# A change to a kernel

A Trainium2 kernel in raw Bass. Each change is traced through the code before it is run; then its result is given, and at the end why.

## The inputs

From the reference program:

~~~python
D_MODEL = 1024
BATCH = 1
SEQ = 256
DEPTH = 4
CTX_LEN = 256
GRID_W = 64
N_MIXERS = 3
EPS = 1e-6
NA_HEADS = 16
NA_HEAD_DIM = D_MODEL // NA_HEADS
NA_KH = 8
NA_KW = 16
NA_SCALE = NA_HEAD_DIM ** -0.5
RET_HEADS = 4
RET_QK_DIM = D_MODEL // RET_HEADS
RET_V_DIM = 2 * D_MODEL // RET_HEADS
RET_CHUNK = 128
ROPE_BASE = 10000.0
CONV_WIDTH = 31
FFN_HIDDEN = 2816
FFN_CONV_WIDTH = 3
N_NA_LAYERS = (DEPTH + 2) // 3
N_RET_LAYERS = (DEPTH + 1) // 3
N_CONV_LAYERS = DEPTH // 3
kernel_name = 'hybrid_na_retnet_conformer_dit'
F32 = jnp.float32
_drawn_inputs = setup_inputs
def setup_inputs(seed: int = 0) -> dict:
    key = jax.random.key(seed)
    ks = iter(jax.random.split(key, 48))
    D = D_MODEL
    def nrm(shape, scale):
        return jax.random.normal(next(ks), shape, F32) * scale
    base_logit = jnp.log(jnp.power(2.0, 5.0 + jnp.arange(RET_HEADS, dtype=F32)) - 1.0)
    return {
        'x': nrm((BATCH, SEQ, D), 1.0),
        'c': nrm((BATCH, D), 1.0),
        'ctx': nrm((BATCH, CTX_LEN, D), 1.0),
        'c_ctx': nrm((D,), 1.0),
        'ada_w': nrm((DEPTH, D, 6 * D), D ** -0.5),
        'ada_b': nrm((DEPTH, 6 * D), 0.02),
        'norm_mix': 1.0 + nrm((DEPTH, D), 0.1),
        'norm_ffn': 1.0 + nrm((DEPTH, D), 0.1),
        'na_w_qkv': nrm((N_NA_LAYERS, D, 3 * D), D ** -0.5),
        'na_w_o': nrm((N_NA_LAYERS, D, D), D ** -0.5),
        'na_q_gain': 1.0 + nrm((N_NA_LAYERS, NA_HEAD_DIM), 0.1),
        'na_k_gain': 1.0 + nrm((N_NA_LAYERS, NA_HEAD_DIM), 0.1),
        'na_rpb': nrm((N_NA_LAYERS, NA_HEADS, 2 * NA_KH - 1, 2 * NA_KW - 1), 0.1),
        'ret_w_q': nrm((N_RET_LAYERS, D, RET_HEADS * RET_QK_DIM), D ** -0.5),
        'ret_w_k': nrm((N_RET_LAYERS, D, RET_HEADS * RET_QK_DIM), D ** -0.5),
        'ret_w_v': nrm((N_RET_LAYERS, D, RET_HEADS * RET_V_DIM), D ** -0.5),
        'ret_w_g': nrm((N_RET_LAYERS, D, RET_HEADS * RET_V_DIM), D ** -0.5),
        'ret_w_o': nrm((N_RET_LAYERS, RET_HEADS * RET_V_DIM, D), (RET_HEADS * RET_V_DIM) ** -0.5),
        'ret_gn_gain': 1.0 + nrm((N_RET_LAYERS, RET_HEADS * RET_V_DIM), 0.1),
        'ret_decay_logit': base_logit + nrm((N_RET_LAYERS, 2, RET_HEADS), 0.1),
        'cv_w_pw1': nrm((N_CONV_LAYERS, D, 2 * D), D ** -0.5),
        'cv_b_pw1': nrm((N_CONV_LAYERS, 2 * D), 0.02),
        'cv_w_dw': nrm((N_CONV_LAYERS, CONV_WIDTH, D), CONV_WIDTH ** -0.5),
        'cv_b_dw': nrm((N_CONV_LAYERS, D), 0.02),
        'cv_ln_g': 1.0 + nrm((N_CONV_LAYERS, D), 0.1),
        'cv_ln_b': nrm((N_CONV_LAYERS, D), 0.02),
        'cv_w_pw2': nrm((N_CONV_LAYERS, D, D), D ** -0.5),
        'cv_b_pw2': nrm((N_CONV_LAYERS, D), 0.02),
        'ffn_w_up': nrm((DEPTH, D, 2 * FFN_HIDDEN), D ** -0.5),
        'ffn_w_dw': nrm((DEPTH, FFN_CONV_WIDTH, FFN_HIDDEN), FFN_CONV_WIDTH ** -0.5),
        'ffn_b_dw': nrm((DEPTH, FFN_HIDDEN), 0.02),
        'ffn_w_down': nrm((DEPTH, FFN_HIDDEN, D), FFN_HIDDEN ** -0.5),
    }
def setup_inputs(seed=0):
    import zlib
    import numpy as np
    out = dict(_drawn_inputs(seed))
    spreads = {}
    factors = {'na_q_gain': 4.091,
     'na_k_gain': 4.361,
     'na_rpb': 8.0,
     'cv_b_pw1': 8.0,
     'cv_b_dw': 8.0,
     'cv_ln_b': 8.0,
     'cv_b_pw2': 6.909,
     'ffn_b_dw': 3.375}
    for name, (base, spread) in spreads.items():
        noise = np.random.default_rng([zlib.crc32(name.encode()), seed]).standard_normal(out[name].shape)
        drawn = base * np.exp(spread * noise) if base else spread * noise
        out[name] = __import__('jax').numpy.asarray(drawn.astype(out[name].dtype))
    for name, factor in factors.items():
        out[name] = (out[name] * factor).astype(out[name].dtype)
    return out
~~~

## The kernel

This version passes the check below. Parts that the changes do not touch are left out, as marked.

~~~python
from contextlib import ExitStack
import numpy as np
import concourse.bass as bass
from concourse import mybir
F32 = mybir.dt.float32
F32R = mybir.dt.float32r
ALU = mybir.AluOpType
ACT = mybir.ActivationFunctionType
AX = mybir.AxisListType.X
P = 128
D = 1024
C = D // P
CTX = 256
SEQ = 256
T = CTX + SEQ
TB = T // P
# ... lines 17 to 19 left out
ALL = slice(0, T)
CT = slice(0, CTX)
XT = slice(CTX, T)
NA_HEADS = 16
NA_HD = D // NA_HEADS
# ... lines 25 to 41 left out
FC = FFN_H // P
DOWN = (8, 8, 6)
SLOTS = 4
# ... lines 45 to 50 left out
ADA_QK = 4
# ... lines 52 to 55 left out
IN_V = 4
OUT_SPLITS = ((17, 19, 21), (13, 14, 15))
IN_HEADS = 0
IN_O = (0, 1, 3, 4)
# ... lines 60 to 65 stand in the diff
        self.first, self.per, self.i = first, per, i
        self.slot = first % SLOTS
        self.n = first + per * i
        self.lap = first // SLOTS + (per // SLOTS) * i
    def ahead(self, k):
        return Step(self.first + k, self.per, self.i)
def plan():
    group, tile, ready, cond = 0, 0, 0, 0
    layers = []
    for layer in range(DEPTH):
        p = {"mix": group, "mix_tile": tile, "mix_ready": ready}
        ready += 2 * C
        if layer % 3 == 0:
            p["v"] = group + 16
            p["o"] = p["v"] + 8
            p["o_ready"] = ready
            ready += C if layer == DEPTH - 1 else 2 * C
            group, tile = p["o"] + 8, tile + 32
        elif layer % 3 == 1:
            p["v"] = group + 16
            p["g"] = p["v"] + 16
            p["o"] = p["g"] + 16
            group, tile = p["o"] + 16, tile + 56
        else:
            p["o"] = group + 2 * C
            p["o_ready"] = ready
            ready += C
            group, tile = p["o"] + 8, tile + 24
# ... lines 94 to 101 left out
        p["up"] = group
# ... lines 103 to 105 left out
        group, tile = p["down"] + C * len(DOWN), tile + 2 * FC + C
        p["end"] = group
        layers.append(p)
    return layers, group
class Heads:
    def __init__(self, layer):
        self.last = layer == DEPTH - 1
        self.blocks = (2, 3) if self.last else (0, 1, 2, 3)
        self.units = [(i, par, b) for i in range(C) for b in self.blocks for par in range(2)]
        self.n = len(self.units)
# ... lines 116 to 122 stand in the diff
    def group(self, n):
# ... lines 124 to 134 stand in the diff
        return sum(b < 2 for _, _, b in self.units[:n + 1])
def bodies(engine, count, unroll=False):
    if unroll:
        yield from range(count)
# ... lines 139 to 146 left out
def build(nc, x, ada, weights, ada_in, ada_bias, gain, na_gain, rpb, na_mask, rope, decay, dist, gn_gain,
# ... lines 148 to 150 left out
    with ctx:
# ... lines 152 to 155 left out
        X = sb("X", [P, C, T])
# ... lines 157 to 191 left out
        peak = sb("peak", [P, 4])
# ... lines 193 to 213 left out
        Ohi, Olo = Out[:, 0:C, :], Out[:, C:2 * C, :]
        QK, V, rel_flat, wide_pT = region(
# ... lines 216 to 236 left out
        prob = ring + [root[:, :], total[:, :]]
# ... lines 238 to 243 left out
        bank = [ctx.enter_context(nc.psum_tensor(f"bank{b}", [P, 512], F32)) for b in range(8)]
# ... lines 245 to 247 left out
        v_made = sem("v_made")
# ... lines 249 to 263 left out
        tile_free = sem("tile_free")
# ... lines 265 to 288 left out
        h_ready = sem("h_ready")
# ... lines 290 to 358 left out
        FREE0 = 4
# ... lines 360 to 404 left out
        def _(sp):
# ... lines 406 to 426 left out
            for layer, p in enumerate(layers):
# ... lines 428 to 431 left out
                done = SLOTS * (ADA_QK - 1) if layer == 0 else 0
# ... lines 433 to 440 left out
        def _(pool):
# ... lines 442 to 464 left out
            def pairs_staged(layer):
# ... lines 466 to 470 left out
                for half in range(2):
                    if half:
                        pool.wait_ge(rel_ready, 2 * j + 1)
                    for par in range(2):
                        for a in range(6):
# ... lines 476 to 478 left out
                            g.dma_start(dst[64 * par:64 * par + 64, :, a, :], src).then_inc(rel_loaded, 16)
# ... lines 480 to 506 left out
            for layer, p in enumerate(layers):
# ... lines 508 to 510 left out
                    out_tile = p["mix_tile"] + 24
                elif layer % 3 == 1:
                    def add(dst, a0, b0):
                        return g.tensor_tensor(dst, decay_t[:, 0, a0:a0 + CTX], decay_t[:, 1, b0:b0 + CTX], ALU.add)
                    for h in range(RET_HEADS):
# ... lines 516 to 521 left out
                        for b, (left, right) in enumerate((((P, 3 * P), (3 * P, P)), ((0, 2 * P), (2 * P, 0)),
# ... lines 523 to 525 left out
                            add(A[h % 2][b][:, CT], *left).then_inc(mask_made, 1)
                            add(A[h % 2][b][:, XT], *right).then_inc(mask_made, 1)
                    pool.wait_ge(ret_out, 3 * RET_HEADS)
                    out_tile = p["mix_tile"] + 48
                else:
                    pool.wait_ge(norm_summed, upto(r, XT))
                    for t in (U, Uhi, Ulo):
                        g.memset(t[:, :, :, 0:CONV_PAD].bitcast(F32), 0.0).then_inc(pads_cleared, 1)
                        g.memset(t[:, :, :, CTX + CONV_PAD:].bitcast(F32), 0.0).then_inc(pads_cleared, 1)
# ... lines 535 to 550 left out
                    out_tile = p["mix_tile"] + 16
# ... lines 552 to 559 left out
        def _(pe):
# ... lines 561 to 568 left out
            def three_moving(dst, st, w, hi, lo, start, stop):
                t.matmul(dst, hi, Whi[:, st.slot, w], start=start, stop=False)
                t.matmul(dst, lo, Whi[:, st.slot, w], start=False, stop=False)
                return t.matmul(dst, hi, Wlo[:, st.slot, w], start=False, stop=stop)
            def tile(index, static, groups, hi, lo, tok, ready=None):
                pe.wait_ge(tile_free, index + 1)
# ... lines 575 to 584 left out
            def two_tiles(index, steps, tok, ready):
                pe.wait_ge(tile_free, index + 2)
                pe.wait_ge(lo_split, steps[1].n + 1)
                for k in range(C):
                    pe.wait_ge(h_ready, ready + k + 1)
# ... lines 590 to 594 left out
            def three_tiles(index, steps, ready, r):
# ... lines 596 to 600 left out
                pe.wait_ge(tile_free, index + 2)
                pe.wait_ge(lo_split, steps[1].n + 1)
                for k in range(C):
                    pe.wait_ge(h_ready, ready + k + 1)
# ... lines 605 to 611 left out
                pe.wait_ge(tile_free, index + 3)
                pe.wait_ge(lo_split, steps[2].n + 1)
                third(CT)
                for k in range(C):
                    pe.wait_ge(h_ready, ready + C + k + 1)
# ... lines 617 to 622 left out
            def last_halves(index, tiles, groups, hi, lo, r):
                for m in tiles:
                    pe.wait_ge(tile_free, index + m + 1)
# ... lines 626 to 633 left out
                done = 0
                for m in tiles:
                    k = 0
                    for st, n in groups[m]:
                        for q in range(n):
# ... lines 639 to 644 left out
                            k, done = k + 1, done + 1
# ... lines 646 to 660 left out
            def norm_sum(r, tok):
                pe.wait_ge(sum_step, sum_first(r + 1) - (2 if tok == CT and HALVED[r] == 2 else 0))
# ... lines 663 to 671 left out
            def first_norm_sum():
                for n, (done, c) in enumerate(((first_added, 3), (first_added_too, 7))):
                    pe.wait_ge(done, 3)
# ... lines 675 to 688 left out
            def first_tile(step, m, chunks):
                pe.wait_ge(lo_split, step.n + 1)
                for k in chunks:
                    pe.wait_ge(h_ready, 2 * k + 2)
# ... lines 693 to 696 left out
            def first_tiles(p, steps):
                pe.wait_ge(tile_free, p["mix_tile"] + 4)
# ... lines 699 to 717 left out
            def tokens_major(first, count, tile0):
                for i, peeled_off in peeled(pe, count // 2):
                    for y in range(2):
                        for b in range(TB):
                            if not peeled_off:
                                pe.wait_ge(tile_free, tile0 + b + 1 + TB * (y - 1) + 2 * TB * i)
                            elif V_BANKS[y][b] < 4:
                                pe.wait_ge(tile_free, tile0 + V_BANKS[y][b] + 1)
                        for quarter in range(4):
                            st = Step(first + 4 * y + quarter, 8, i)
                            pe.wait_ge(lo_split, st.n + 1)
                            for q in range(2):
                                k = 2 * quarter + q
                                for b in range(TB):
                                    tk = slice(P * b, P * b + P)
                                    last = three_moving(bank[V_BANKS[y][b]][:, :], st, slice(512 * q, 512 * q + 512),
                                                        Hhi[:, k, tk], Hlo[:, k, tk], k == 0, k == C - 1)
# ... lines 735 to 742 stand in the diff
                    for q in range(2):
# ... lines 744 to 750 stand in the diff
                j = layer // 3
                last_layer = layer == DEPTH - 1
                qk0 = 2 * C * j
                def head_sum(k_static, k, tok):
# ... lines 755 to 757 left out
                for nth, tok in ((0, ALL), (1, XT if last_layer else ALL)):
                    for i, first in ((0, True), (1, False)) if layer == 0 else peeled(pe, 2):
# ... lines 760 to 770 left out
                        elif together:
                            three_tiles(p["mix_tile"], steps[:3], p["mix_ready"], 2 * layer)
                        for m in range(4 if together and layer == 0 else 0, 4):
                            k = 8 * nth + m + 4 * i
                            if not (together and m < 3):
                                tile(p["mix_tile"] + k, m, [(steps[m], C)], Hhi, Hlo, tok)
# ... lines 777 to 784 left out
                    pe.wait_ge(mod_ready, 4 * ADA_FIRST)
                values_early(p["v"], p["mix_tile"] + 16)
                h = Heads(layer)
                v0 = (TB + 2) * j
                def late_values(n):
                    b, k = divmod(n, C)
                    st = Step(p["v"] + 4 + k // 2)
                    if b == 0:
                        pe.wait_ge(lo_split, st.n + 1)
                    elif k == 0:
                        pe.wait_ge(v_made, v0 + 2 + b)
                    tk = slice(P * b, P * b + P)
                    last = three_moving(bank[7][:, :], st, slice(512 * (k % 2), 512 * (k % 2) + 512),
                                        Hhi[:, k, tk], Hlo[:, k, tk], k == 0, k == C - 1)
# ... lines 799 to 802 left out
                def scores(n):
                    i, par, b = h.units[n]
                    keys = CT if b < 2 else ALL
# ... lines 806 to 812 stand in the diff
                        pe.wait_ge(narrow_copied, h.narrow(n))
                    else:
                        pe.wait_ge(wide_copied, h.wide(n))
                def turn(n):
                    i, par, b = h.units[n]
# ... lines 818 to 823 left out
                    for kb in range(2 if b < 2 else TB):
                        last = t.transpose(bank[4 + n % 2][:, P * kb:P * kb + P], prob[n % 6][:, P * kb:P * kb + P],
                                           ident[:, :])
                    last.then_inc(p_turned, 1)
                def attend(n):
# ... lines 829 to 849 stand in the diff
                    items = h.items(s)
                    for n in items[:1]:
                        late_values(n)
# ... lines 853 to 857 left out
                    if 2 * s - 7 in h.ends:
                        attend(2 * s - 7)
                tok = XT if last_layer else ALL
                pe.wait_ge(h_ready, p["o_ready"] + (C if last_layer else 2 * C))
                groups = [[(Step(p["o"] + m), C)] for m in range(C)]
                for m in range(C if last_layer else C - 2):
                    tile(p["mix_tile"] + 24 + m, m, groups[m], Ohi, Olo, tok)
                if not last_layer:
                    last_halves(p["mix_tile"] + 28, (2, 3), groups[4:], Ohi, Olo, 1)
            def retention(p):
                for i, first in peeled(pe, 4):
                    if first:
                        three_tiles(p["mix_tile"], [Step(p["mix"] + m) for m in range(3)], p["mix_ready"], 2)
                    for m in range(3 if first else 0, 4):
                        tile(p["mix_tile"] + m + 4 * i, m, [(Step(p["mix"] + m, 4, i), C)], Hhi, Hlo, ALL)
                tokens_major(p["v"], 4, p["mix_tile"] + 16)
                pe.wait_ge(rope_step, 17)
                def scores(h):
                    for kb in range(TB):
                        if h and kb < 3:
                            pe.wait_ge(weighted, 3 * (h - 1) + kb + 1)
                        elif h == 0 and kb in (0, 2):
                            pe.wait_ge(tile_free, FREE0 + p["mix_tile"] + (28 if kb == 0 else 29))
                        dst = bank[kb][:, :] if kb < 2 else bank[2][:, CTX * (kb - 2):CTX * (kb - 1)]
# ... lines 882 to 886 left out
                def mix_values(h):
                    for kb in range(TB):
                        pe.wait_ge(score_lo, 3 * h + min(kb, 2) + 1)
                        for b in range(0 if kb < 2 else 2, TB):
                            if h and kb == 0:
                                pe.wait_ge(gn_done, TB * (h - 1) + b + 1)
                            if h == 0 and kb == 0 and b == 0:
                                pe.wait_ge(tile_free, FREE0 + p["mix_tile"] + 32)
# ... lines 895 to 910 left out
                            tile(p["mix_tile"] + 32 + m, m, [(Step(p["g"] + m), C)], Hhi, Hlo, ALL)
                    mix_values(h)
                tile(p["mix_tile"] + 34, 2, [(Step(p["g"] + 2), C)], Hhi, Hlo, ALL)
# ... lines 914 to 922 left out
                        tile(p["mix_tile"] + 32 + m + 4 * i, m, [(Step(p["g"] + m, 4, i), C)], Hhi, Hlo, ALL)
                groups = [[(Step(p["o"] + 2 * m), 8), (Step(p["o"] + 2 * m + 1), 8)] for m in range(C)]
                for m in range(C - 1):
                    tile(p["mix_tile"] + 48 + m, m, groups[m], Yhi, Ylo, ALL,
                         (tile_free, FREE0 + p["mix_tile"] + 32) if m == 0 else None)
                last_halves(p["mix_tile"] + 52, (3,), groups[4:], Yhi, Ylo, 3)
            def conv(p):
# ... lines 930 to 932 left out
                        three_tiles(p["mix_tile"], steps + [steps[1].ahead(1)], p["mix_ready"], 4)
                    else:
                        for m in range(1 if c == 1 else 0, 2):
                            tile(p["mix_tile"] + 2 * c + m, 2 * c + m, [(steps[m], C)], Hhi, Hlo, ALL)
# ... lines 937 to 976 left out
                for n, (done, count, part) in enumerate(((ln_added, 3, total), (ln_added_too, 2, root),
                                                         (ln_square, C, LN_SQUARES[C - 1]))):
                    pe.wait_ge(done, count)
# ... lines 980 to 990 left out
                        two_tiles(p["mix_tile"] + 16, [Step(p["o"] + m) for m in range(2)], ALL, p["o_ready"])
                    for m in range(2 if first else 0, 4 if first else 2):
                        tile(p["mix_tile"] + 16 + m + 4 * i, m, groups[m if first else 4 + m], Hhi, Hlo, ALL)
                last_halves(p["mix_tile"] + 20, (2, 3), groups[4:], Hhi, Hlo, 5)
# ... lines 995 to 1044 left out
        def _(act):
            a = nc.scalar
            def split_group(st):
                act.wait_ge(raw_loaded[st.slot], 16 * (st.lap + 1))
                a.activation(Whi[:, st.slot, :], raw[:, st.slot, :], ACT.Copy).then_inc(hi_split, 1)
# ... lines 1050 to 1056 left out
            def sum_products(n, per=0, i=0):
# ... lines 1058 to 1060 left out
                a.activation(w, w, ACT.Copy, accum_out=cond_sum[:, n % COND_SLOTS, 0:1]).then_inc(cond_summed, 1)
# ... lines 1062 to 1068 left out
            def square_last(r, tok):
                if tok == CT:
                    act.wait_ge(ctx_added, ctx_first(r + 1))
                else:
                    act.wait_ge(tile_free, FREE0 + residual_end(r))
                a.activation(last_square[:, tok], X[:, C - 1, tok], ACT.Square).then_inc(last_squared, streams(tok))
            def root_of_norm(r, tok):
                act.wait_ge(norm_summed, upto(r, tok))
                cols = slice(2 * token_blocks(tok)[0], 2 * token_blocks(tok)[-1] + 2)
                a.activation(token_root[:, cols], bank[4][:, cols], ACT.Sqrt, bias=eps[:, :], scale=1.0 / D)\
                    .then_inc(norm_root, streams(tok))
            def high(r, half, first, end):
                k0 = 2 * C * r + (C * half if r < 2 * DEPTH - 1 else 0)
                hs = XT if half else CT
                for c in range(first, end):
                    act.wait_ge(norm_scaled, k0 + c + 1)
                    a.activation(Hhi[:, c, hs], ring[c % 4][:, hs], ACT.Identity,
                                 bias=mod[:, r // 2 % 2, 3 * C * (r % 2) + c, half:half + 1]).then_inc(h_hi, 1)
            def norm_apply(r, following):
# ... lines 1088 to 1094 left out
                square_last(r, CT)
                root_of_norm(r, CT)
# ... lines 1097 to 1105 left out
            def na(layer, p):
# ... lines 1107 to 1109 left out
                def root_of(k_static, k, tok):
                    act.wait_ge(qk_summed, qk0 + k + 1)
                    a.activation(na_root[:, k_static % 4, tok], bank[4 + k_static % 2][:, tok], ACT.Sqrt,
                                 bias=eps[:, :], scale=1.0 / NA_HD).then_inc(qk_root, 1)
# ... lines 1114 to 1120 stand in the diff
                    else:
                        act.wait_ge(v_block, (TB - 1) * j + b + 1)
                    a.activation(V[:, b, 512:1024], bank[7][:, :], ACT.Copy).then_inc(v_made, 1)
                if layer:
# ... lines 1125 to 1136 left out
                        root_of(3, 8 * nth + 3 + 4 * i, tok)
                if layer == 0:
                    act.wait_ge(ada_used, ADA_QK)
                    for n in range(COND_SLOTS):
# ... lines 1141 to 1151 stand in the diff
                    reload(3, p["cond_end"])
                h = Heads(layer)
                def copy_turned(n):
                    i, par, b = h.units[n]
# ... lines 1156 to 1159 left out
                    a.activation(wide_pT[:, h.parity(i), par, :, P * (b - 2):P * (b - 1)],
                                 bank[4 + n % 2][:, :].rearrange("p (k q) -> p k q", q=P), ACT.Copy)\
                        .then_inc(wide_copied, 1)
                def exponentials(n):
                    i, par, b = h.units[n]
                    keys = CT if b < 2 else ALL
# ... lines 1166 to 1177 stand in the diff
                        evict_late(h.block_after(s))
                    for n in (2 * s, 2 * s + 1):
                        if n < h.n:
                            exponentials(n)
                        if 0 <= n - 6 < h.n and h.units[n - 6][2] >= 2:
                            copy_turned(n - 6)
                    if 2 * s - 9 in h.ends:
# ... lines 1185 to 1193 left out
            def retention(p):
# ... lines 1195 to 1198 left out
                a.activation(small[:, 1, :], small[:, 0, :], ACT.Exp, scale=-1.0).then_inc(lg_step, 1)
                act.wait_ge(lg_step, 3)
                a.activation(small[:, 2, :], small[:, 1, :], ACT.Ln, bias=1.0).then_inc(lg_step, 1)
# ... lines 1202 to 1204 left out
                for i in bodies(act, 2):
                    for y in range(2):
                        for quarter in range(4):
                            split(Step(p["v"] + 4 * y + quarter, 8, i))
                        act.wait_ge(weights_used, Step(p["v"] + 4 * y + 3, 8, i).n + 1)
                        for b in range(TB):
                            a.activation(Vhi[:, b, bass.ts(2 * i + y, 512)], bank[V_BANKS[y][b]][:, :], ACT.Copy)\
                                .then_inc(ret_v_hi, 1)
                act.wait_ge(lg_step, 6)
                def decays(h):
                    act.wait_ge(dist_loaded, 16 * (h + 1))
                    for way in range(2):
                        lg = log_gamma[:, RET_HEADS * way + h:RET_HEADS * way + h + 1]
                        a.activation(decay_t[:, way, :], decay_t[:, way, :], ACT.Exp, scale=lg).then_inc(decayed, 1)
                def high_scores(h):
                    act.wait_ge(ret_scored, 3 * h + 3)
                    for b in range(3):
                        act.wait_ge(weighted, 3 * h + b + 1)
                        a.activation(Ahi[h][b], A[h % 2][b], ACT.Copy).then_inc(score_hi, 1)
                decays(0)
                high_scores(0)
                for h in range(RET_HEADS):
# ... lines 1227 to 1233 left out
                    a.activation(sd4[:, :], mv[:, :, 1], ACT.Sqrt, bias=eps[:, :]).then_inc(gn_root, 1)
                    if h == 2:
                        split(Step(p["g"]))
                for c in range(RET_VC):
                    act.wait_ge(gn_turned, c + 1)
                    a.activation(OT[:, c, :], bank[4 + c % 4][:, :], ACT.Copy).then_inc(ot_copied, 1)
                a.preload_act_table(ACT.Silu)
                for i, first in peeled(act, 4):
                    for m in range(4):
# ... lines 1243 to 1248 left out
                        a.activation(Yhi[:, m + 4 * i, :], ring[m], ACT.Copy).then_inc(y_hi, 1)
# ... lines 1250 to 1252 left out
            def conv(p):
# ... lines 1254 to 1264 left out
                a.activation(w_hi[:, :, :], cvf[:, :, pe_first:pe_first + PE_TAPS], ACT.Copy).then_inc(filter_split, 1)
                act.wait_ge(filter_split, 2)
                for c in range(C):
# ... lines 1268 to 1270 left out
                    a.activation(glu_s[:, k, :], bank[2 * k + 1][:, :], ACT.Sigmoid,
                                 bias=cvb[:, 1, c:c + 1]).then_inc(glu_sigmoid, 1)
                    if c == 0:
                        split(steps[0])
                    act.wait_ge(tile_free, FREE0 + p["mix_tile"] + 2 * c + 1)
# ... lines 1276 to 1279 left out
                    a.activation(Uhi[:, k, :, CONV_PAD:CONV_PAD + CTX], U[:, k, :, CONV_PAD:CONV_PAD + CTX],
                                 ACT.Copy).then_inc(u_hi, 1)
# ... lines 1282 to 1313 left out
                for c in range(C):
# ... lines 1315 to 1318 left out
                    a.activation(Hhi[:, c, :], hb[:, c % 2, :], ACT.Copy).then_inc(h_hi, 1)
# ... lines 1320 to 1322 left out
            def ffn(layer, p):
# ... lines 1324 to 1329 left out
                for i in bodies(act, FC // 2):
                    for m in range(4):
                        split(Step(p["up"] + m, 4, i))
                        k = m // 2
                        act.wait_ge(tile_free, FREE0 + p["up_tile"] + m + 1 + 4 * i)
                        if m % 2 == 0:
                            a.activation(cv[:, k, tok], cv[:, k, tok], ACT.Gelu_apprx_tanh).then_inc(gelu_done, 1)
                        else:
                            a.activation(Ghi[:, k + 2 * i, tok], cv[:, k, tok], ACT.Copy).then_inc(g_hi, 1)
# ... lines 1339 to 1369 left out
            for c in range(C):
                for half, hs in halves(ALL):
                    act.wait_ge(norm_scaled, 2 * c + half + 1)
                    a.activation(Hhi[:, c, hs], ring[(2 * c + half) % 4][:, hs], ACT.Identity,
                                 bias=mod[:, 0, c, half:half + 1]).then_inc(h_hi, 1)
# ... lines 1375 to 1388 left out
        def _(dve):
# ... lines 1390 to 1429 left out
            def ada_store(index, piece=None):
# ... lines 1431 to 1433 left out
                v.tensor_reduce(ada_sum[:, :, :], strips, axis=AX, op=ALU.add).then_inc(strips_added, 1)
# ... lines 1435 to 1456 left out
            def normed_chunks(r, half, first, end):
                layer, part = r // 2, r % 2
                hs = XT if half else CT
                ready = layers[layer]["ffn_ready" if part else "mix_ready"]
                ready += C * half if r < 2 * DEPTH - 1 else 0
                def low(c):
                    dve.wait_ge(h_hi, ready + c + 1)
                    v.scalar_tensor_tensor(Hlo[:, c, hs], ring[c % 4][:, hs],
                                           mod[:, layer % 2, 3 * C * part + c, half:half + 1],
                                           Hhi[:, c, hs].bitcast(F32), ALU.add, ALU.subtract).then_inc(h_ready, 1)
                if first == 0:
                    dve.wait_ge(norm_rstd, upto(r, XT if half else CT))
                for c in range(first, end):
                    if c >= 4:
                        dve.wait_ge(h_ready, ready + c - 3)
                    v.scalar_tensor_tensor(ring[c % 4][:, hs], X[:, c, hs], scale[:, part, c, half:half + 1],
                                           spread_bank(r, hs)[:, hs], ALU.mult, ALU.mult).then_inc(norm_scaled, 1)
# ... lines 1474 to 1485 left out
            def first_scale(half, done):
                at = slice(4 * half, 4 * half + 4)
                dve.wait_ge(mod_ready, 8 * (half + 1))
                v.scalar_tensor_tensor(scale[:, 0, at, :], mod[:, 0, C + 4 * half:C + 4 * half + 4, :], 1.0,
                                       gains[:, 0, 0, at].unsqueeze(2).to_broadcast([P, 4, 2]),
                                       ALU.add, ALU.mult).then_inc(done, 1)
                dve.wait_ge(done, 1)
            def first_chunks(first, end, splits):
                def low(n):
                    c, half = divmod(n, 2)
                    hs = XT if half else CT
                    dve.wait_ge(h_hi, n + 1)
                    v.scalar_tensor_tensor(Hlo[:, c, hs], ring[n % 4][:, hs], mod[:, 0, c, half:half + 1],
                                           Hhi[:, c, hs].bitcast(F32), ALU.add, ALU.subtract).then_inc(h_ready, 1)
                for c in range(first, end):
                    for half, hs in halves(ALL):
                        n = 2 * c + half
                        if n >= 4:
                            dve.wait_ge(h_ready, n - 3)
                        v.scalar_tensor_tensor(ring[n % 4][:, hs], X[:, c, hs], scale[:, 0, c, half:half + 1],
                                               spread_bank(0, ALL)[:, hs], ALU.mult, ALU.mult).then_inc(norm_scaled, 1)
# ... lines 1507 to 1511 left out
            def norm_halves(r, tiles, add_half, following):
# ... lines 1513 to 1526 left out
                add_half(tiles[-1], bank[6], 1, XT, tile_free)
# ... lines 1528 to 1532 left out
            def add_half(layer, part):
                def add(m, src, half, hs, done):
                    v.scalar_tensor_tensor(X[:, m, hs], src[:, hs], mod[:, layer % 2, C * (3 * part + 2) + m, half:half + 1],
                                           X[:, m, hs], ALU.mult, ALU.add).then_inc(done, 1)
                return add
            def residual(layer, part, src, m, tok):
                for half, hs in halves(tok):
                    gate = mod[:, layer % 2, bass.ds(C * (3 * part + 2) + m, 1), half]
                    last = v.scalar_tensor_tensor(X[:, m, hs], src[:, hs], gate, X[:, m, hs], ALU.mult, ALU.add)
                last.then_inc(tile_free, 1)
            def projected(layer, part, first, stride, tok, hosted, end=0):
# ... lines 1544 to 1558 left out
                    cond_flush(end)
                if whole < C:
                    for q in range(stride * (C - whole) - 2):
                        split(Step(first + stride * whole + q))
# ... lines 1563 to 1577 stand in the diff
                last_layer = layer == DEPTH - 1
                qk0 = 2 * C * j
                for nth, tok in ((0, ALL), (1, XT if last_layer else ALL)):
                    part = 1 - nth
                    def normed(m, k, i, tok):
# ... lines 1583 to 1585 left out
                        v.scalar_tensor_tensor(QK[:, C * part + m + 4 * i, tok], bank[m][:, tok],
                                               qk_gain[:, j, part:part + 1],
                                               na_root[:, m, tok], ALU.mult, ALU.mult).then_inc(tile_free, 1)
# ... lines 1589 to 1602 left out
                v.memset(rel_flat[:, 0:CTX], 0.0).then_inc(biased, 1)
# ... lines 1604 to 1606 left out
                def peaks(n):
                    i, par, b = h.units[n]
                    keys = CT if b < 2 else ALL
                    dve.wait_ge(scored, h.u0 + n + 1)
                    if b >= 2:
# ... lines 1612 to 1622 stand in the diff
                    if s >= 4 and h.units[2 * s - 8][2] < 2:
                        dve.wait_ge(narrow_scaled, h.narrow(2 * s - 7))
                    v.reciprocal(rinv[:, s % 4, :], psum_p[:, s % 4, :]).then_inc(inverted, 1)
                def scale_wide(s):
                    if h.units[2 * s][2] >= 2:
                        dve.wait_ge(inverted, h.u0 // 2 + s + 1)
                        for par in range(2):
                            p = prob[(2 * s + par) % 6]
                            v.tensor_scalar(p, p, rinv[:, s % 4, par:par + 1], None, ALU.mult).then_inc(wide_scaled, 1)
                def copy_turned(n):
                    i, par, b = h.units[n]
                    dve.wait_ge(p_turned, h.u0 + n + 1)
                    if n >= 8:
                        dve.wait_ge(attended, n // 4 - 1)
                    v.tensor_copy(narrow_pT[:, par, :, P * b:P * b + P],
                                  bank[4 + n % 2][:, CT].rearrange("p (k q) -> p k q", q=P)).then_inc(narrow_copied, 1)
                def out_low(n):
# ... lines 1640 to 1646 stand in the diff
                    if 2 * s < h.n:
                        peaks(2 * s)
                    if 2 * s < h.n:
                        peaks(2 * s + 1)
# ... lines 1651 to 1657 left out
                    if 2 * s - 9 in h.ends:
# ... lines 1659 to 1661 left out
                dve.wait_ge(v_made, v0 + 2 + TB)
                dve.sem_inc(tile_free, TB)
# ... lines 1664 to 1666 left out
            def retention(p):
# ... lines 1668 to 1677 left out
                for i in bodies(dve, 4):
                    for k in range(2):
# ... lines 1680 to 1687 left out
                        v.tensor_copy(QKr[:, j, CT], first[:, CT]).then_inc(tile_free, 1)
                        v.tensor_tensor(rope_t[:, 2, :], second[:, XT], sin, ALU.mult)
                        v.tensor_tensor(rope_t[:, 3, :], second[:, XT], cos, ALU.mult)
                        v.tensor_copy(QKr[:, j + 1, CT], second[:, CT]).then_inc(tile_free, 1)
                        dve.wait_ge(tile_free, FREE0 + p["mix_tile"] + 2 * k + 2 + 4 * i)
# ... lines 1693 to 1697 left out
                for i in bodies(dve, 2):
                    for y in range(2):
                        for quarter in range(4):
                            split(Step(p["v"] + 4 * y + quarter, 8, i))
                        for b in range(TB):
                            dve.wait_ge(ret_v_hi, TB * y + b + 1 + 2 * TB * i)
                            at = bass.ts(2 * i + y, 512)
                            v.tensor_tensor(Vlo[:, b, at], bank[V_BANKS[y][b]][:, :], Vhi[:, b, at].bitcast(F32),
                                            ALU.subtract).then_inc(tile_free, 1)
# ... lines 1707 to 1736 left out
                for i, first in peeled(dve, 4):
                    for m in range(4):
# ... lines 1739 to 1745 left out
                        v.tensor_tensor(Ylo[:, m + 4 * i, :], ring[m], Yhi[:, m + 4 * i, :].bitcast(F32),
                                        ALU.subtract).then_inc(tile_free, 1)
                projected(1, 0, p["o"], 2, ALL, lambda m: ())
            def conv(p):
# ... lines 1750 to 1765 left out
                for c in range(C):
# ... lines 1767 to 1770 left out
                    v.scalar_tensor_tensor(U[:, k, :, inside], bank[2 * k][:, :].rearrange("p (s n) -> p s n", s=2),
                                           cvb[:, 0, c:c + 1], pair, ALU.add, ALU.mult).then_inc(tile_free, 1)
                    if c == 0:
                        split(steps[0])
                    dve.wait_ge(tile_free, FREE0 + p["mix_tile"] + 2 * c + 1)
                    dve.sem_inc(tile_free, 1)
                    done = (len(taps) + 1) * c
                    for n, tap in enumerate(taps):
                        w = cvf[:, c, tap:tap + 1]
                        acc = sums[n % 2]
                        if n < 2:
                            v.tensor_scalar(acc, U[:, k, :, tap:tap + CTX], w, None, ALU.mult).then_inc(tap_done, 1)
                        else:
                            dve.wait_ge(tap_done, done + n - 1)
# ... lines 1785 to 1795 left out
                    dve.wait_ge(tap_done, done + len(taps))
# ... lines 1797 to 1814 left out
                def low(c):
                    dve.wait_ge(h_hi, p["o_ready"] + c + 1)
                    v.tensor_tensor(Hlo[:, c, :], hb[:, c % 2, :], Hhi[:, c, :].bitcast(F32), ALU.subtract)\
                        .then_inc(h_ready, 1)
                for c in range(C):
                    if c >= 2:
                        dve.wait_ge(h_ready, p["o_ready"] + c - 1)
# ... lines 1822 to 1825 left out
                def biased_out(c, src, tok):
                    dve.wait_ge(tile_free, FREE0 + p["mix_tile"] + 16 + c - 1)
# ... lines 1828 to 1836 left out
                def add(c, src, half, hs, done):
                    if half == 0:
                        dve.wait_ge(tile_free, FREE0 + p["mix_tile"] + 16 + c - 1)
# ... lines 1840 to 1844 left out
            def ffn(layer, p):
# ... lines 1846 to 1848 left out
                for i, first in peeled(dve, FC // 2):
                    for m in range(4):
# ... lines 1851 to 1853 left out
                        if m % 2 == 0:
# ... lines 1855 to 1863 left out
                            v.scalar_tensor_tensor(c3[:, :, :-1], u3[:, :, 1:], f[:, 0, 2:3], c3[:, :, :-1],
                                                   ALU.mult, ALU.add).then_inc(tile_free, 1)
                            split(st)
                        else:
                            dve.wait_ge(gelu_done, FC * layer + k + 1 + 2 * i)
                            v.tensor_tensor(cv[:, k, tok], cv[:, k, tok], bank[m][:, tok], ALU.mult)\
                                .then_inc(tile_free, 1)
# ... lines 1871 to 1879 left out
            dve.sem_inc(tile_free, FREE0)
# ... lines 1881 to 1899 left out
            dve.wait_ge(h_ready, C)
# ... lines 1901 to 2000 left out
~~~

## The check

Each version is built for the chip and then run in the instruction-level simulator with its race detector on. The run must end, and the outputs must be finite and agree with the reference within bounds. A version can fail by a data race, a semaphore race, a deadlock, NaN or inf, wrong values, a read of memory that it has not written, or a refusal by the build. The simulator fills memory that was never written with NaN and refuses most reads of bytes that still belong to an earlier tile.

## Change 1, to the kernel above

~~~diff
--- before.py
+++ after.py
@@ -60,6 +60,7 @@
 IN_DOWN = ((0, 0, 1, 1) + tuple(range(2, 21)), tuple(g for g in range(20) if g % 4 != 3))
 HALVED = (0, 2, 1, 1, 1, 2, 1, 0)
 V_BANKS = (6, 7, 0, 1), (2, 3, 4, 5)
+EARLY_BANKS = (7, 6, 0, 1)
 FAR = 1e30
 class Step:
     def __init__(self, first, per=0, i=0):
@@ -116,7 +117,7 @@
         self.u0 = 8 * C if self.last else 0
         self.wide0 = 4 * C if self.last else 0
         per = 2 * len(self.blocks)
-        self.fill = (3, 3, 2) * TB if self.last else (3, 3, 2) + (2,) * 12
+        self.fill = (0,) + (2, 3, 3) * TB if self.last else (0, 4) * 8
         self.filled = [sum(self.fill[:s]) for s in range(len(self.fill) + 1)]
         self.splits = OUT_SPLITS[self.last]
         self.ends = {n: (n // per, 0 if n % 8 == 3 and not self.last else 1) for n in range(3, self.n, 4)}
@@ -124,11 +125,16 @@
         return n // 4
     def parity(self, i):
         return i % 2 if self.last else 0
+    def out_bank(self, n):
+        i, stream = self.ends[n]
+        return 6 if i < C // 2 else 6 + (i % 2 if self.last else stream)
+    def out_free(self, n):
+        return max([m // 4 + 1 for m in self.ends if m < n and self.out_bank(m) == self.out_bank(n)], default=0)
     def items(self, s):
         return range(self.filled[s], self.filled[s + 1]) if s < len(self.fill) else range(0)
     def block_after(self, s):
         done = self.filled[s] if 0 < s < len(self.filled) else 0
-        return done // C - 1 if done and done % C == 0 else None
+        return done // C - 1 if done and done % C == 0 and self.fill[s - 1] else None
     def wide(self, n):
         return self.wide0 + sum(b >= 2 for _, _, b in self.units[:n + 1])
     def narrow(self, n):
@@ -735,8 +741,8 @@
                             last.then_inc(weights_used, 1)
             def values_early(first, tile0):
                 for b in range(TB):
-                    if V_BANKS[0][b] < 4:
-                        pe.wait_ge(tile_free, tile0 + V_BANKS[0][b] + 1)
+                    if EARLY_BANKS[b] < 4:
+                        pe.wait_ge(tile_free, tile0 + EARLY_BANKS[b] + 1)
                 for quarter in range(4):
                     st = Step(first + quarter)
                     pe.wait_ge(lo_split, st.n + 1)
@@ -744,7 +750,7 @@
                         k = 2 * quarter + q
                         for b in range(TB):
                             tk = slice(P * b, P * b + P)
-                            last = three_moving(bank[V_BANKS[0][b]][:, :], st, slice(512 * q, 512 * q + 512),
+                            last = three_moving(bank[EARLY_BANKS[b]][:, :], st, slice(512 * q, 512 * q + 512),
                                                 Hhi[:, k, tk], Hlo[:, k, tk], k == 0, k == C - 1)
                     last.then_inc(weights_used, 1)
             def na(layer, p):
@@ -806,7 +812,7 @@
                     half = slice(64 * par, 64 * par + 64)
                     if n >= 4:
                         pe.wait_ge(exped, h.u0 + n - 3)
-                    t.matmul(bank[n % 4][:, keys], QK[half, i, P * b:P * b + P], QK[half, 8 + i, keys],
+                    t.matmul(bank[(n + 2) % 4][:, keys], QK[half, i, P * b:P * b + P], QK[half, 8 + i, keys],
                              start=True, stop=True).then_inc(scored, 1)
                 def copies(n):
                     if h.units[n][2] < 2:
@@ -829,21 +835,21 @@
                     i, stream = h.ends[n]
                     copies(n - 1)
                     copies(n)
-                    if h.group(n) >= 1:
-                        pe.wait_ge(h_ready, p["o_ready"] + h.group(n))
+                    if h.out_free(n):
+                        pe.wait_ge(h_ready, p["o_ready"] + h.out_free(n))
                     if i >= C // 2:
                         pe.wait_ge(v_made, v0 + 2 + TB)
                     turned = wide_pT[:, h.parity(i), :, :, :] if stream else narrow_pT
                     n_keys = TB if stream else 2
                     for kb in range(n_keys):
                         for par in range(2):
-                            last = t.matmul(bank[6][64 * par:64 * par + 64, 0:CTX],
+                            last = t.matmul(bank[h.out_bank(n)][64 * par:64 * par + 64, 0:CTX],
                                             V[:, kb, NA_HD * (2 * i + par):NA_HD * (2 * i + par + 1)],
                                             turned[:, par, kb, :], start=kb == 0, stop=kb == n_keys - 1)
                     last.then_inc(attended, 1)
                 for s in range(h.n // 2 + 4):
-                    if s == 0:
-                        pe.wait_ge(tile_free, FREE0 + p["mix_tile"] + 2 * C + TB)
+                    if s < 2:
+                        pe.wait_ge(tile_free, FREE0 + p["mix_tile"] + 2 * C + TB * s)
                     for n in (2 * s, 2 * s + 1):
                         if n < h.n:
                             scores(n)
@@ -1114,7 +1120,7 @@
                 def evict_early():
                     act.wait_ge(weights_used, p["v"] + 4)
                     for b in range(2, TB):
-                        a.activation(V[:, b, 0:512], bank[V_BANKS[0][b]][:, :], ACT.Copy).then_inc(v_made, 1)
+                        a.activation(V[:, b, 0:512], bank[EARLY_BANKS[b]][:, :], ACT.Copy).then_inc(v_made, 1)
                 def evict_late(b):
                     if b == TB - 1:
                         act.wait_ge(weights_used, p["v"] + 8)
@@ -1141,11 +1147,12 @@
                         load_weights(n)
                 a.preload_act_table(ACT.Exp)
                 for q in range(4):
+                    if q == 3:
+                        evict_early()
                     split(Step(p["v"] + q))
                     if layer == 0 and q:
                         sum_products(q - 1)
                         reload(q - 1, p["cond_end"])
-                evict_early()
                 split(Step(p["v"] + 4))
                 if layer == 0:
                     sum_products(3)
@@ -1166,12 +1173,12 @@
                     act.wait_ge(peaked, h.u0 + n + 1)
                     if n >= 6:
                         act.wait_ge(p_turned, h.u0 + n - 5)
-                    a.activation(prob[n % 6][:, keys], bank[n % 4][:, keys], ACT.Exp, bias=peak[:, n % 4:n % 4 + 1],
+                    a.activation(prob[n % 6][:, keys], bank[(n + 2) % 4][:, keys], ACT.Exp, bias=peak[:, n % 4:n % 4 + 1],
                                  scale=1.0 if b < 2 else -1.0, accum_out=psum_p[:, n // 2 % 4, par:par + 1]).then_inc(exped, 1)
                 def out_high(n):
                     i, stream = h.ends[n]
                     act.wait_ge(attended, h.u0 // 4 + n // 4 + 1)
-                    a.activation(Ohi[:, i, XT if stream else CT], bank[6][:, 0:CTX], ACT.Copy)\
+                    a.activation(Ohi[:, i, XT if stream else CT], bank[h.out_bank(n)][:, 0:CTX], ACT.Copy)\
                         .then_inc(h_hi, 1)
                 for s in range(h.n // 2 + 5):
                     if h.block_after(s) is not None:
@@ -1563,15 +1570,18 @@
                     norm_halves(r, tuple(range(whole, C)), add_half(layer, part),
                                 [Step(first + stride * C - 2 + n) for n in range(2)])
             def values_early(first, hosts, made):
-                for quarter in range(4):
+                def step(quarter):
                     split(Step(first + quarter))
                     if hosts:
                         weigh(quarter, hb[:, :, :].rearrange("p k t -> p (k t)"), follows=quarter >= COND_SLOTS)
+                for quarter in range(3):
+                    step(quarter)
                 dve.wait_ge(weights_used, first + 4)
                 for b in range(2):
-                    v.tensor_copy(V[:, b, 0:512], bank[V_BANKS[0][b]][:, :]).then_inc(tile_free, 1)
+                    v.tensor_copy(V[:, b, 0:512], bank[EARLY_BANKS[b]][:, :]).then_inc(tile_free, 1)
                 dve.wait_ge(v_made, made + 2)
                 dve.sem_inc(tile_free, 2)
+                step(3)
                 split(Step(first + 4))
             def na(layer, p):
                 j = layer // 3
@@ -1612,11 +1622,11 @@
                         at = CTX + (2 * i + par) * 6 * GRID_W + (2 * GRID_W if b == 2 else 0)
                         bias = bass.AP(rel_flat[:, :].tensor, rel_flat[:, :].offset,
                                        [list(rel_flat[:, :].ap[0]), [at, 2], [1, CTX]])
-                        sx = bank[n % 4][:, :].rearrange("p (s k) -> p s k", s=2)
+                        sx = bank[(n + 2) % 4][:, :].rearrange("p (s k) -> p s k", s=2)
                         v.tensor_tensor_reduce(sx, sx, bias, -1.0, 3e38, ALU.add, ALU.min,
                                                accum_out=peak[:, n % 4:n % 4 + 1]).then_inc(peaked, 1)
                     else:
-                        v.tensor_reduce(peak[:, n % 4:n % 4 + 1], bank[n % 4][:, keys], axis=AX, op=ALU.max,
+                        v.tensor_reduce(peak[:, n % 4:n % 4 + 1], bank[(n + 2) % 4][:, keys], axis=AX, op=ALU.max,
                                         negate=True).then_inc(peaked, 1)
                 def invert_sums(s):
                     dve.wait_ge(exped, h.u0 + 2 * s + 2)
@@ -1640,7 +1650,7 @@
                     i, stream = h.ends[n]
                     hs = XT if stream else CT
                     dve.wait_ge(h_hi, p["o_ready"] + n // 4 + 1)
-                    v.tensor_tensor(Olo[:, i, hs], bank[6][:, 0:CTX], Ohi[:, i, hs].bitcast(F32),
+                    v.tensor_tensor(Olo[:, i, hs], bank[h.out_bank(n)][:, 0:CTX], Ohi[:, i, hs].bitcast(F32),
                                     ALU.subtract).then_inc(h_ready, 1)
                 dve.wait_ge(biased, j + 1)
                 for s in range(h.n // 2 + 5):
~~~

### Trace

1. The hunks in order.
- `EARLY_BANKS = (7, 6, 0, 1)`: early value blocks 0 and 1 swap banks 6 and 7.
- `Heads`: `fill` becomes `(0,) + (2, 3, 3) * TB` or `(0, 4) * 8`; new `out_bank` and `out_free`; `block_after` also needs `fill[s - 1]`.
- PE `values_early`: banks and waits by `EARLY_BANKS`.
- `scores`: bank `(n + 2) % 4`.
- `attend`: output in `out_bank(n)`, wait by `out_free(n)`; `s < 2` waits `tile_free` for `2 * C + TB * s`.
- ACT: `evict_early` banks, and its place before the split at q == 3; `exponentials` and `out_high` banks.
- DVE: `values_early` evicts before `step(3)`; `peaks` and `out_low` banks.

2. Early banks. PE writes block b in 7, 6, 0, 1. DVE copies b = 0, 1 (banks 7, 6); ACT copies b = 2, 3 (banks 0, 1). Only banks below 4 wait: `tile0 + 1` and `tile0 + 2`, the freeing of tiles 12 and 13 with FREE0 = 4. Blocks 0 and 1 had the same pair of banks with no wait between them, so the swap opens no new pair of accesses. Closed.

3. Does evicting before the last split deadlock? ACT runs `evict_early()` with `act.wait_ge(weights_used, p["v"] + 4)` before `split(Step(p["v"] + 3))`; DVE does likewise before `step(3)`. `weights_used` reaches v+4 only when PE has used group v+3, which needs `lo_split` v+4. If `split(st)` prepared group st itself, this would be a cycle. The body of `split` is left out; only `split_group` is printed, so the distance has to come from its calls.

4. In `ffn`, DVE issues the operation that frees the tile (`.then_inc(tile_free, 1)`) and then `split(st)`; in `conv`, ACT reads `bank[2 * k + 1]` and only then calls `split(steps[0])`. A split of the step's own group would come after the matmul that needs it, so `split` works ahead. The distance: late values read groups v+4 to v+7, and `late_values` with b == 0 waits for all four. The last visible call before the loop is `split(Step(p["v"] + 4))`. A distance of 3 makes that group v+7, whose slot is group v+3's and needs `weights_used` v+4, available there. A distance of 4 would need v+5, released only inside the loop. The three entries of `OUT_SPLITS` then make o+0 to o+2, after the late values. With distance 3, group v+3 is prepared by `split(v+0)`, before both moved waits, and `split(v+3)` makes v+6. The cycle does not exist on this reading, which the printed calls support.

5. Layer 0 hosting. ACT reaches q == 3 after `sum_products(1)` and `reload(1, ...)`, which need DVE's weigh 1, before DVE's eviction. DVE then waits `v_made` made+2, supplied by `evict_early`, which waits on PE only. `step(3)` needs ACT's split at q == 3, which follows the eviction with no DVE wait between. `sum_products(2)` needs weigh 2 and `sum_products(3)` weigh 3, both issued by then. No cycle is visible.

6. `tile_free` at s = 0. The value is FREE0 + mix_tile + 16: all 16 QK tiles are freed, so QK is written and banks 2 and 3 are free for units 0 and 1. Could `dve.sem_inc(tile_free, 2)` stand in for a late QK increment? It fires after `v_made`, after PE's `weights_used` v+4, after `lo_split` v+4, whose DVE instruction follows the QK evictions on a queue the Trainium skill (PSUM page) gives as strict FIFO. The two copies also follow the QK evictions there. Thus no substitution.

7. `tile_free` at s = 1. The value is +20, requiring both DVE copies and the `sem_inc` of 2 after ACT's two evictions. Units 2 and 3 write banks 0 and 1, after that. Unit 4 goes to bank 2 and waits `exped` for unit 0, the same bank; unit 63 goes to bank 1, as does unit 59. Scores, both forms of `peaks` and `exponentials` use `(n + 2) % 4`; `peak` keeps its own `n % 4`, which does not name a bank.

8. Late values. `late_values(0)` writes bank 7 with only a `lo_split` wait. `fill[0]` is 0, so item 0 comes at s = 1, after the +20 wait, when bank 7 has been copied. Sums: 4 × 8 = 32 and 8 × 4 = 32. Normal layers have `filled` 0,0,4,4,8,8,...: `block_after` gives block 0 at s = 4, none at s = 5 because `fill[4]` is 0, then blocks 1, 2, 3 at 8, 12, 16. Last layer: 4, 7, 10, 13. Each block is evicted once.

9. Waits on those evictions. Normal layers: item 8 comes at PE s = 5, its eviction at ACT s = 4. Last layer: item 8 at PE s = 4, eviction at the start of ACT s = 4, needing only item 7 at PE s = 3 and earlier exponentials and turns; the old fill had this same-step relation at s = 3. Last weights are released at s = 15 or s = 12; the out splits begin at 17 or 13, so none stands before its release.

10. Is a step of four items issued in full? `items[:1]` is printed; the remainder is in lines left out. The old maximum was three. A remainder taken as `items[1:]` covers four; nothing printed drops the fourth. This stays a residual risk.

11. Output banks, normal layer. n = 31: bank 6, `out_free` 7 (m = 27). n = 35 (i = 4, stream 0): bank 6, `out_free` 8. n = 39: bank 7, `out_free` 0, so no `h_ready` wait, but `i >= C // 2` waits `v_made` v0+6, the last read of bank 7 by `evict_late(3)`. n = 43: bank 6, waits 9, the `out_low(35)` that follows `out_high(35)`. n = 63: bank 7, waits 14 (m = 55). The first, n = 3, comes at s = 5, after the +20 wait freed bank 6.

12. Last layer. n = 19: bank 6, waits 4. n = 23: bank 7, no `h_ready` wait, `v_made` covers it. n = 27 waits 5, n = 31 waits 6. `attend(19)` at PE s = 13 needs ACT's eviction at the start of s = 13; ACT s = 12 needs scores 24, 25, turns of 18, 19 and `attend(15)` at PE s = 11. No cycle.

13. PE may now run one output ahead of `out_low`. Does that free a probability buffer early? The printed `narrow_pT` copy waits `attended`, PE's own completion, and reads by `attend` wait on `copies`. The wide copy's wait is left out. `out_high` waits `attended` n//4+1 and `out_low` waits `h_hi` n//4+1, each with the same `out_bank(n)`. Before the o tiles PE waits for all 16 (or 8) `h_ready`, so both banks are read by then.

14. Weighing: the gravest suspicion was the wait on `weights_used` ahead of the last early split. It closes through the look-ahead of `split`, an inference from printed calls. The riskiest new access is the first attend into bank 7, closed by `pe.wait_ge(v_made, v0 + 2 + TB)`. What remains is the unseen split body and the unseen issue of a fourth item. The forecast is a pass.

Verdict before the run: it passes the check (chance of passing: 84 in 100).

### Result

The version passed the check. It also gave the right result on a Trainium2 chip.

## Why change 1 passed

A near version failed with a semaphore race:

~~~text
SemaphoreRace: DVE (I-17511) increments semaphore 142:tile_free from 290 to 292 and is not ordered after PE (I-9626)'s wait for it >= 289, which can be met by DVE (I-17508) (incremented it to 289) and also by this update: on hardware the wait may pass after either.
~~~

From that version to this one:

~~~diff
--- before.py
+++ after.py
@@ -118,5 +118,5 @@
         self.wide0 = 4 * C if self.last else 0
         per = 2 * len(self.blocks)
-        self.fill = (3, 3, 2) * TB if self.last else (0, 4) * 8
+        self.fill = (0,) + (2, 3, 3) * TB if self.last else (0, 4) * 8
         self.filled = [sum(self.fill[:s]) for s in range(len(self.fill) + 1)]
         self.splits = OUT_SPLITS[self.last]
@@ -796,6 +796,4 @@
                     b, k = divmod(n, C)
                     st = Step(p["v"] + 4 + k // 2)
-                    if n == 0:
-                        pe.wait_ge(tile_free, FREE0 + p["mix_tile"] + 2 * C + 1)
                     if b == 0:
                         pe.wait_ge(lo_split, st.n + 1)
~~~

The easiest place to break is `late_values(0)`, which writes bank 7 with only a `lo_split` wait while early block 0 may still be there. Two lines keep it right: `self.fill = (0,) + (2, 3, 3) * TB` puts item 0 at s = 1 on the last layer, and `if s < 2:` with `2 * C + TB * s` makes s = 1 wait for 4 + 268 + 20 = 292.

The near version kept `(3, 3, 2) * TB` there, so item 0 came at s = 0, behind its own wait for `2 * C + 1`, which is 289. DVE's first early copy raises `tile_free` to 289, the second to 290, and `dve.sem_inc(tile_free, 2)` to 292. The message names the 289 update and the 290 to 292 update as two that can meet the wait. If the latter came before the copies had counted, 288 + 2 would pass 289 with bank 7 perhaps unread (likely, not run).

The rule behind the message: an update that can meet a wait must be ordered after it, or after the increments that the wait counted, unless the wait needs it. 292 needs every one. The s = 0 wait for 288 is likely met already through `lo_split`, whose split body is not printed. In the other na layer, `(0, 4) * 8` already placed item 0 behind the +20 wait.

The trace in hindsight. Step 8 decided it: `fill[0]` is 0, so the first late value follows the +20 wait. Step 7 lists the increments behind that total, and step 6 asks the near version's question of the s = 0 wait, whether `dve.sem_inc(tile_free, 2)` could stand in. Step 14 ranks the moved evictions and the first attend into bank 7 above this place, though the near run shows this one is fragile. Steps 3 to 6 rest on a split distance of 3 inferred from calls, and step 10 on the unprinted rest of the items; the pass settles that neither the moved waits nor the four-item step breaks the check. Step 13 left the wide copy's wait open, and the pass covers that too.

To carry over. When early and late work trade banks, check that the first late write follows a semaphore total that needs every increment of the eviction, a separate `sem_inc` included, or a partial count where each increment left out is ordered after the wait or after the increments that it counted.
